# A change to a kernel

A Trainium2 kernel in raw Bass. Each change is traced through the code before it is run; then its result is given, and at the end why.

## The inputs

From the reference program:

~~~python
D_MODEL = 2048
BATCH = 1
SEQ = 256
DEPTH = 1
DIFF_HEADS = 8
DIFF_HEAD_DIM = 64
DIFF_V_DIM = 2 * DIFF_HEAD_DIM
DIFF_WIDTH = DIFF_HEADS * DIFF_V_DIM
SWA_Q_HEADS = 16
SWA_KV_HEADS = 4
SWA_GROUP = SWA_Q_HEADS // SWA_KV_HEADS
SWA_HEAD_DIM = 64
SWA_WIDTH = SWA_Q_HEADS * SWA_HEAD_DIM
SWA_KV_WIDTH = SWA_KV_HEADS * SWA_HEAD_DIM
WINDOW = 128
Q_BLOCK = 128
D_FF = 5504
NORM_EPS = 1e-6
N_BRANCHES = 2
NEG_INF = -1e30
COL_SIZES = (DIFF_WIDTH, DIFF_WIDTH, DIFF_WIDTH, SWA_WIDTH, SWA_KV_WIDTH, SWA_KV_WIDTH, N_BRANCHES * D_MODEL)
IN_COLS = DIFF_WIDTH * 3 + SWA_WIDTH + 2 * SWA_KV_WIDTH + N_BRANCHES * D_MODEL
kernel_name = "hybrid_diffattn_swa_sink_gated_macaron"
_drawn_inputs = setup_inputs
def setup_inputs(seed: int = 0) -> dict:
    key = jax.random.key(seed)
    ks = jax.random.split(key, 20)
    f32 = jnp.float32
    def w(k, shape, fan_in):
        return jax.random.normal(k, shape, f32) * (fan_in ** -0.5)
    def gain(k, dim):
        return 1.0 + 0.02 * jax.random.normal(k, (DEPTH, dim), f32)
    return {
        "x": jax.random.normal(ks[0], (BATCH, SEQ, D_MODEL), f32),
        "ffn1_norm_pre": gain(ks[1], D_MODEL),
        "ffn1_w_in": w(ks[2], (DEPTH, D_MODEL, 2 * D_FF), D_MODEL),
        "ffn1_w_out": w(ks[3], (DEPTH, D_FF, D_MODEL), D_FF),
        "ffn1_norm_post": gain(ks[4], D_MODEL),
        "mix_norm_pre": gain(ks[5], D_MODEL),
        "w_in": w(ks[6], (DEPTH, D_MODEL, IN_COLS), D_MODEL),
        "diff_lambda": 0.1 * jax.random.normal(ks[7], (DEPTH, 4, DIFF_HEAD_DIM), f32),
        "diff_subln": gain(ks[8], DIFF_V_DIM),
        "swa_sinks": 0.5 * jax.random.normal(ks[9], (DEPTH, SWA_Q_HEADS), f32),
        "w_branch_diff": w(ks[10], (DEPTH, DIFF_WIDTH, D_MODEL), DIFF_WIDTH),
        "w_branch_swa": w(ks[11], (DEPTH, SWA_WIDTH, D_MODEL), SWA_WIDTH),
        "w_out": w(ks[12], (DEPTH, D_MODEL, D_MODEL), D_MODEL),
        "mix_norm_post": gain(ks[13], D_MODEL),
        "ffn2_norm_pre": gain(ks[14], D_MODEL),
        "ffn2_w_in": w(ks[15], (DEPTH, D_MODEL, 2 * D_FF), D_MODEL),
        "ffn2_w_out": w(ks[16], (DEPTH, D_FF, D_MODEL), D_FF),
        "ffn2_norm_post": gain(ks[17], D_MODEL),
    }
def setup_inputs(seed=0):
    import zlib
    import numpy as np
    out = dict(_drawn_inputs(seed))
    spreads = {}
    factors = {'ffn1_norm_pre': 3.036,
     'ffn1_norm_post': 4.606,
     'diff_subln': 11.218,
     'swa_sinks': 17.708,
     'mix_norm_post': 10.917,
     'ffn2_norm_pre': 18.579,
     'ffn2_norm_post': 117.278}
    for name, (base, spread) in spreads.items():
        noise = np.random.default_rng([zlib.crc32(name.encode()), seed]).standard_normal(out[name].shape)
        drawn = base * np.exp(spread * noise) if base else spread * noise
        out[name] = __import__('jax').numpy.asarray(drawn.astype(out[name].dtype))
    for name, factor in factors.items():
        out[name] = (out[name] * factor).astype(out[name].dtype)
    return out
~~~

## The kernel

This version passes the check below. Parts that the changes do not touch are left out, as marked.

~~~python
from contextlib import ExitStack
import numpy as np
import concourse.bass as bass
from concourse import mybir
F32 = mybir.dt.float32
F32R = mybir.dt.float32r
BF16 = mybir.dt.bfloat16
ALU = mybir.AluOpType
ACT = mybir.ActivationFunctionType
AX = mybir.AxisListType
P = 128
CW = 512
D_MODEL, SEQ, D_FF = 2048, 256, 5504
MT = SEQ // P
KT = D_MODEL // P
FT = D_FF // P
HEADS, HD = 8, 64
# ... lines 18 to 22 left out
MASKED = 1e34
SUBS = 8
NG = D_MODEL // CW
PAIRS = D_FF // CW
TAIL = D_FF - PAIRS * CW
OUT_GROUPS = [3] * 5 + [4] * 7
assert sum(OUT_GROUPS) == FT
# ... lines 30 to 43 stand in the diff
PC_BC = PC_A + 2 * (PAIRS + 1)
PC_QK = PC_BC + 8
PC_SK = PC_QK + 12
PC_O = PC_SK + 2
PC_D = PC_O + 8
PC_EF = PC_D + 2 * NG
PC_F = PC_EF + 8
NO_SPLIT = 14
PC_PRE, SKIP_PRE = [PC_START, PC_BC, PC_EF], [0, 0, NO_SPLIT]
SC_START, SC_BC, SC_O, SC_EF = 0, 8, 16, 20
U_B = PAIRS + 1
# ... lines 55 to 60 left out
R_PRE = [0, 2, 12]
R_POST = [1, 11, 13]
R_HEAD = 3
ROOTS = 14
ROOT_STEPS = [(n, m) for n in range(ROOTS) for m in ((0, 1) if n in R_POST else (None,))]
def root_count(n, m=None):
    return ROOT_STEPS.index((n, m)) + 1
SKEW = 4
PIECES = [(0, 0), (1, 0), (0, 1), (1, 1), (2, 0), (2, 1), (3, 0), (3, 1)]
UPDATES = [0, 1, 4, 6, 2, 3, 5, 7]
Q_X, Q_Y, Q_O = [0, 16, 48], [8, 40, 56], 24
FULL_SUBS = [[2 * j, 2 * j + 1] for j in range(SUBS)]
ATT_CHUNKS = GATE_CHUNKS + 1
# ... lines 74 to 86 left out
def layer_kernel(nc, x, ffn1_norm_pre, ffn1_w_in, ffn1_w_out, ffn1_norm_post, mix_norm_pre, w_in,
                 diff_lambda, diff_subln, swa_sinks, w_branch_diff, w_branch_swa, w_out,
                 mix_norm_post, ffn2_norm_pre, ffn2_w_in, ffn2_w_out, ffn2_norm_post, out):
    with ExitStack() as ctx:
        base = (nc.sbuf_base + 31) // 32 * 32
        place = [base]
        def region(words):
            at = place[0]
            place[0] += 4 * words
            return at
        def sb(name, shape, dt, at):
            return nc.alloc_sbuf_tensor_at(name, shape, dt, offset=at)
        HALF = KT * P
        r_x = region(MT * D_MODEL)
        r_h = region(4 * HALF)
        r_act = region(2 * FT * SEQ)
# ... lines 103 to 107 left out
        h_hi = [sb(f"h_hi{m}", [P, KT, P], F32R, r_h + 8 * m * HALF) for m in range(MT)]
        h_lo = [sb(f"h_lo{m}", [P, KT, P], F32R, r_h + 8 * m * HALF + 4 * HALF) for m in range(MT)]
        y = [sb(f"y{m}", [P, D_MODEL], F32, r_h + 8 * m * HALF) for m in range(MT)]
        gain = sb("gain", [P, D_MODEL], F32, r_h + 12 * HALF)
        a_hi = sb("a_hi", [P, FT, SEQ], F32R, r_act)
        a_lo = sb("a_lo", [P, FT, SEQ], F32R, r_act + 4 * FT * SEQ)
        at = r_act
        qk = sb("qk", [P, 24, SEQ], F32, at)
        skt = sb("skt", [P, KV_HEADS, SEQ], F32, at + 4 * 24 * SEQ)
        dv = sb("dv", [P, MT, WIDTH], F32, at + 4 * 28 * SEQ)
        sv = sb("sv", [P, MT, KV_HEADS * HD], F32, at + 4 * 36 * SEQ)
        gates = sb("gates", [P, MT, 2 * D_MODEL], F32, at + 4 * 38 * SEQ)
# ... lines 120 to 125 stand in the diff
        w_hi = sb("w_hi", [P, 4, 2, CW], F32R, r_hi)
        w_lo = sb("w_lo", [P, 4, 2, CW], F32R, r_lo)
        stage = sb("stage", [P, MT, CW], F32, r_stage)
        ident = sb("ident", [P, P], F32, region(P))
        dist = sb("dist", [P, 2, 3 * P], F32, region(6 * P))
        junk = sb("junk", [P, CW], BF16, region(CW // 2))
        rows = sb("rows", [P, 2, P], F32, r_act)
        cols = sb("cols", [P, 3 * KT + 1], F32, region(56))
        lamp = sb("lamp", [P, 4, HD], F32, r_act + 8 * P)
        lprod = sb("lprod", [P, 2, HD], F32, r_act + 8 * P + 16 * HD)
# ... lines 136 to 141 left out
        half = sb("half", [P, 2], F32, region(8))
# ... lines 143 to 147 left out
        root = sb("root", [P, ROOTS, MT], F32, region(32))
# ... lines 149 to 156 left out
        ctx.enter_context(nc.sbuf_tensor("arena", [P, (place[0] - base) // 4], F32))
        acc = ctx.enter_context(nc.psum_tensor("acc", [P, 2, MT, CW], F32))
        tp = ctx.enter_context(nc.psum_tensor("tp", [P, 4, CW], F32))
        def sem(name):
            return ctx.enter_context(nc.semaphore(name))
# ... lines 162 to 166 left out
        raw_in = [sem(f"raw_in{s}") for s in range(4)]
# ... lines 168 to 171 left out
        hi_ready = sem("hi_ready")
        lo_ready = sem("lo_ready")
        multiplied = sem("multiplied")
        tile0_done = sem("tile0_done")
        acc_free = [sem("acc_free0"), sem("acc_free1")]
        turned = sem("turned")
        scaled = sem("scaled")
        piece_hi = sem("piece_hi")
        piece_out = sem("piece_out")
# ... lines 181 to 183 left out
        root_ready = sem("root_ready")
        cols_turned = sem("cols_turned")
        cols_copied = sem("cols_copied")
# ... lines 187 to 192 left out
        nmax_ready = sem("nmax_ready")
        exp_ready = sem("exp_ready")
        mixed = sem("mixed")
        p_turned = sem("p_turned")
        p_copied = sem("p_copied")
        pv_done = sem("pv_done")
# ... lines 199 to 208 stand in the diff
        out_d = out[0].rearrange("(m p) n -> p m n", p=P)
        block = ctx.enter_context(nc.Block())
        @block.sync
        def _(sp):
            def load(b8, j, w, row, tiles, col, width):
                if not (isinstance(b8, int) and 4 * b8 + j < 4):
                    sp.wait_ge(lo_ready, b8 * 8 + (2 * j - 6))
                src = w[row:row + tiles * P, bass.ds(col, width)].rearrange("(k p) n -> p k n", p=P)
                sp.dma_start(raw[:, j % 4, 0:tiles, 0:width], src).then_inc(raw_in[j % 4], 16)
            def chunk(b8, w, col, width=CW):
# ... lines 219 to 232 stand in the diff
                    for j, tiles in enumerate(OUT_GROUPS):
                        load(b8 + 3 * n, j, w, row * P, tiles, n * CW, CW)
                        row += tiles
            def load_x(q):
                sp.dma_start(xs[:, :, q * CW:(q + 1) * CW], x_d[:, :, q * CW:(q + 1) * CW]).then_inc(x_in[q], 16)
            load_x(0)
            for g in range(2):
                for h, landed in ((0, raw_in[g]), (1, odd_in[g])):
                    row = (4 * g + 2 * h) * P
                    src = w1_in[row:row + 2 * P, 0:CW].rearrange("(k p) n -> p k n", p=P)
                    sp.dma_start(raw[:, g, 2 * h:2 * h + 2, :], src).then_inc(landed, 16)
                load_x(g + 1)
            load(A8, 2, w1_in, 8 * P, 4, 0, CW)
# ... lines 246 to 250 left out
            sp.dma_start(rows[2 * KT:2 * KT + 1, 1, :], diff_subln[0:1, :]).then_inc(late_rows_in, 16)
            sp.dma_start(lamp[:], diff_lambda.rearrange("a b c -> a (b c)").partition_broadcast(P))\
                .then_inc(small_in, 16)
            sp.dma_start(sink[:], swa_sinks[0:1, :].partition_broadcast(P)).then_inc(small_in, 16)
# ... lines 255 to 282 left out
            def link(ins):
                steps[0] += 1
                ins.then_inc(gp_step, 1)
                gp.wait_ge(gp_step, steps[0])
# ... lines 287 to 310 left out
        def _(pe):
            def chunk(b8, par, lhs, subs, width=CW, before=None, at=0, skew=()):
                def products(j, m):
                    if before and (j, m) in before:
                        before[j, m]()
                    if m == 0:
                        if before and j in before:
                            before[j]()
                        pe.wait_ge(lo_ready, b8 * 8 + (at + j + 1))
                    for t, k in enumerate(subs[j]):
                        first = j == 0 and t == 0
                        last = j == len(subs) - 1 and t == len(subs[j]) - 1
                        s = (at + j) % 4
                        wh, wl = w_hi[:, s, t, 0:width], w_lo[:, s, t, 0:width]
                        xh, xl = lhs(k, m)
                        o = acc[:, par, m, 0:width]
                        nc.tensor.matmul(o, xh, wh, start=first, stop=False)
                        nc.tensor.matmul(o, xh, wl, start=False, stop=False)
                        mm = nc.tensor.matmul(o, xl, wh, start=False, stop=last)
                    if m == 1:
                        mm.then_inc(multiplied, 1)
                    elif j == len(subs) - 1 and j in skew and skew[0] > 0:
                        mm.then_inc(tile0_done, 1)
                order = [(j, m) for j in range(len(subs)) if j not in skew for m in range(MT)]
                run = [(j, m) for m in range(MT) for j in skew]
                if skew and skew[0] == 0:
                    order = run + order
                else:
                    order += run
                for j, m in order:
                    products(j, m)
            def from_h(k, m):
                return h_hi[m][:, k, :], h_lo[m][:, k, :]
# ... lines 344 to 347 left out
            def turn(src, b, tiles):
                for t in range(tiles):
                    mm = nc.tensor.transpose(tp[:, b, t * P:(t + 1) * P], src(t), ident[:])
                mm.then_inc(turned, 1)
            def turn_stage(pieces, tiles=4):
                pe.wait_ge(piece_out, pieces)
                for m in range(MT):
                    turn(lambda t: stage[:, m, t * P:(t + 1) * P], m, tiles)
            def boundary(pc, ready, src):
                def piece(i):
                    q, m = PIECES[i]
                    ready(i)
                    if i >= 4:
                        pe.wait_ge(piece_out, pc + i - 3)
                    elif pc:
                        pe.wait_ge(piece_out, pc)
                    turn(lambda t: src(4 * q + t, m), bank(i), 4)
                def have(n):
                    pe.wait_ge(piece_out, pc + n)
# ... lines 367 to 372 left out
                else:
                    start = {(0, 0): lambda: (piece(0), have(1)), (1, 0): lambda: piece(1),
                             (2, 0): lambda: (pe.wait_ge(cols_copied, 1), piece(2), piece(3), have(2)),
                             (0, 1): lambda: have(3)}
                return first_two, {
                        **start,
                        (1, 1): lambda: (piece(4), piece(5)), (2, 1): lambda: have(4),
                        (3, 1): lambda: (piece(6), piece(7)),
                        (4, 0): lambda: have(5), (4, 1): lambda: have(6),
                        (6, 0): lambda: have(7), (6, 1): lambda: have(8)}
# ... lines 383 to 404 stand in the diff
                    turn_stage(pc + 2 * PAIRS, TAIL // P)
                return hook
            def down(b8, uses, lhs, subs, pieces, turn_last=None, turn_first=None):
                def two(t, hook):
                    for par in range(2):
                        pe.wait_ge(acc_free[par], 2 * (uses[par] + t))
                        late = {len(subs) - (3 if len(subs) > 8 else 2): lambda: pe.wait_ge(piece_out, pieces)}
                        if hook and par == 0:
                            late[2] = hook
                        if turn_first and par and t:
                            late[len(subs) - 2, 1] = turn_first
                        chunk(b8 + (2 * t + par) * (len(subs) // 8), par, lhs, subs, before=late,
                              skew=range(len(subs) - SKEW, len(subs)) if par and t else ())
                two(0, turn_last)
                two(1, None)
            def turn_rows(group, n, b):
                nc.tensor.transpose(tp[:, b, 0:n], rows[0:n, group, :], ident[0:n, 0:n]).then_inc(cols_turned, 1)
# ... lines 422 to 436 left out
            def turn_qk(c, par, i):
                def hook():
                    pe.wait_ge(acc_free[par], 2 * (U_C + i + 1))
                    turn_stage(PC_QK + 2 * c)
# ... lines 441 to 505 left out
                def hook():
                    if q == 0:
                        pe.wait_ge(o_scaled, HEADS)
                        pe.wait_ge(score_read, UNITS)
                    elif q == 1:
                        pe.wait_ge(o_read, UNITS)
                    for m in range(MT):
                        if q >= 2:
                            pe.wait_ge(piece_out, PC_O + 2 * q + m - 3)
                        turn(lambda t: o_tile(4 * q + t, m), bank(2 * q + m), 4)
# ... lines 516 to 518 left out
            for g in range(ATT_CHUNKS):
                c = QKV_CHUNKS - 1 + g
                pe.wait_ge(acc_free[c % 2], 2 * (U_C + c // 2))
                chunk(C8 + c, c % 2, from_h, FULL_SUBS, before=chunk_hooks(hooks, g),
                      skew=range(SUBS - SKEW, SUBS) if g == ATT_CHUNKS - 1 else ())
            def branch(n, first, second, skew=()):
                for par, hk in ((0, first), (1, second)):
                    if not (skew and par == 0):
                        pe.wait_ge(acc_free[par], 2 * (U_D[par] + n))
                    chunk(D8 + n, par, from_h, FULL_SUBS[4 * par:4 * par + 4], before=hk, at=4 * par,
                          skew=() if par else skew)
            def turn_z(n):
                def hook():
                    pe.wait_ge(z_ready, 2 * n)
                    turn_stage(PC_D + 2 * (n - 1))
# ... lines 534 to 546 left out
        def _(act):
            def split(b8, j):
# ... lines 549 to 552 left out
                if s % 2 == 0:
                    act.wait_ge(raw_in[g % 4], b8 * 16 + 16 * (g // 4 + 1))
                elif isinstance(b8, int) and 8 * b8 + s in (1, 3):
                    act.wait_ge(odd_in[g], 16)
                if not (isinstance(b8, int) and 8 * b8 + s < 4):
                    act.wait_ge(multiplied, b8 * 8 + (s - 3))
                nc.scalar.activation(w_hi[:, s % 4], raw[:, g % 4, s % 2 * 2:s % 2 * 2 + 2], ACT.Copy)\
                    .then_inc(hi_ready, 1)
            def steps(b8, n, before=None):
                for j in range(n):
# ... lines 563 to 568 stand in the diff
                for m in range(MT):
                    nc.scalar.activation(dst(m), tp[:, m, 0:tiles * P], ACT.Copy).then_inc(piece_hi, 1)
            def piece_parts(sc0):
                def take(*pieces):
                    for i in pieces:
                        q, m = PIECES[i]
                        act.wait_ge(scaled, sc0 + i + 1)
                        nc.scalar.activation(h_hi[m][:, 4 * q:4 * q + 4, :], stage[:, i % 2, :], ACT.Copy)\
# ... lines 577 to 582 left out
            def square(n, src, total):
                if not (isinstance(n, int) and n == 0):
                    act.wait_ge(squared, n)
                nc.scalar.activation(junk[:, 0:src.shape[-1]], src, ACT.Square, accum_out=total)\
                    .then_inc(squared, 1)
            def square_x(k):
                def hook():
                    for m in range(MT):
                        for q in range(NG):
                            if k == 0:
                                act.wait_ge(x_in[q], 16)
# ... lines 594 to 616 stand in the diff
                        5: lambda: plain_hi(lambda m: a_hi[:, 4 * PAIRS:4 * PAIRS + n, m * P:(m + 1) * P], n)}
            def down(b8, units, k, g_d, after, first=None):
                act.wait_ge(multiplied, 8 * b8)
                act.dma_start(gain[:], g_d[0:1, :].partition_broadcast(P)).then_inc(gain_in, 16)
                def square_y(n, m):
                    square(Q_Y[k] + 2 * n + m, acc[:, n % 2, m, :], ssq[:, m, n:n + 1])
                subs = 8 * units
                for n in range(NG - 1):
                    n8 = b8 + n * units
                    steps(n8, subs, first if n == 0 else None)
                    act.wait_ge(multiplied, (n8 + units) * 8)
# ... lines 628 to 633 left out
                def tile1():
                    act.wait_ge(multiplied, (n8 + units) * 8)
# ... lines 636 to 648 left out
            def to_stage(par, c):
                act.wait_ge(turned, PC_QK + 2 * c)
                act.wait_ge(multiplied, (C8 + c) * 8 + 8)
                for m in range(MT):
                    nc.scalar.activation(stage[:, m, :], acc[:, par, m, :], ACT.Copy,
                                         scale=root[:, R_PRE[1], m:m + 1]).then_inc(acc_free[par], 1)
# ... lines 655 to 700 left out
                def hook():
                    act.wait_ge(multiplied, 8 * D8 - 4 if q < 2 else 8 * D8)
                    for m in range(MT):
                        if q >= 2:
                            act.wait_ge(turned, PC_O + 2 * q + m + 1)
                            src = tp[:, bank(2 * q + m), :]
                        else:
                            act.wait_ge(scaled, SC_O + 2 * q + m + 1)
                            src = stage[:, m, :]
                        nc.scalar.activation(h_hi[m][:, 4 * q:4 * q + 4, :], src, ACT.Copy).then_inc(piece_hi, 1)
# ... lines 711 to 718 left out
            for g in range(ATT_CHUNKS):
# ... lines 720 to 724 left out
                for m in range(MT):
# ... lines 726 to 733 left out
                    nc.scalar.activation(sv[:, m, :], acc[:, 0, m, KW:2 * KW], ACT.Copy,
                                         scale=root[:, rs, m:m + 1]).then_inc(acc_free[0], 1)
            def sigmoids(n):
                def hook():
                    for m in range(MT):
                        for side in range(2):
                            g = gates[:, m, bass.ds(side * D_MODEL + n * CW, CW)]
                            nc.scalar.activation(g, g, ACT.Sigmoid).then_inc(sig_ready, 1)
# ... lines 742 to 747 left out
            with act.Fori(1, NG) as n:
                steps(D8 + n, 8, {2: sigmoids(n), 5: await_turned(PC_D + 2 * (n - 1)),
# ... lines 750 to 754 left out
        def _(dve):
            chain = [0]
            def link(ins):
                chain[0] += 1
                ins.then_inc(dve_step, 1)
                dve.wait_ge(dve_step, chain[0])
            def split(b8, j):
                s = j + LEAD
                if isinstance(b8, int) and 8 * b8 + s >= TOTAL_SUBS:
                    return
                g = s // 2
                dve.wait_ge(hi_ready, b8 * 8 + (s + 1))
                nc.vector.tensor_tensor(w_lo[:, s % 4], raw[:, g % 4, s % 2 * 2:s % 2 * 2 + 2],
                                        w_hi[:, s % 4].bitcast(F32), ALU.subtract).then_inc(lo_ready, 1)
            def steps(b8, n, before=None):
                for j in range(n):
# ... lines 771 to 776 stand in the diff
                    nc.vector.tensor_tensor(lo(m), tp[:, m, 0:tiles * P].rearrange("p (t n) -> p t n", n=P),
                                            hi(m).bitcast(F32), ALU.subtract).then_inc(piece_out, 1)
            def pieces_of(pc, skip, order, gains):
                def scale(*pieces):
                    for i in pieces:
                        q, m = order[i]
                        if gains(q) is None:
                            continue
                        dve.wait_ge(turned, pc + i + 1)
                        if i >= 2:
                            dve.wait_ge(piece_out, pc + i - 1)
                        nc.vector.tensor_tensor(stage[:, i % 2, :].rearrange("p (t n) -> p t n", n=P),
                                                tp[:, bank(i), :].rearrange("p (t n) -> p t n", n=P), gains(q),
                                                ALU.mult).then_inc(scaled, 1)
                def lo(*pieces):
                    for i in pieces:
                        q, m = order[i]
                        dve.wait_ge(piece_hi, pc - skip + i + 1)
                        src = stage[:, i % 2, :] if gains(q) is not None else tp[:, bank(i), :]
                        nc.vector.tensor_tensor(h_lo[m][:, 4 * q:4 * q + 4, :], src.rearrange("p (t n) -> p t n", n=P),
                                                h_hi[m][:, 4 * q:4 * q + 4, :].bitcast(F32),
                                                ALU.subtract).then_inc(piece_out, 1)
                return scale, lo
            def boundary(k):
                scale, lo = pieces_of(PC_PRE[k], SKIP_PRE[k], PIECES, pre_gain(k))
# ... lines 802 to 806 left out
            def variance(n, total, width, factor=1.0, ms=slice(0, MT)):
                nc.vector.tensor_scalar(var[:, n, ms], total, 1.0 / (width * factor ** 2), EPS / factor ** 2,
                                        ALU.mult, ALU.add).then_inc(var_ready, 1)
            def pre_norm(k):
                def hook():
                    dve.wait_ge(squared, Q_X[k] + 8)
                    link(nc.vector.tensor_reduce(ssum[:], ssx[:], AX.X, ALU.add))
                    variance(R_PRE[k], ssum[:], D_MODEL)
                return hook
            def residual(k):
                def update(*pieces):
                    for i in pieces:
                        q, m = (i % NG, i // NG) if k == 2 else PIECES[i]
                        dve.wait_ge(root_ready, root_count(R_POST[k], m))
                        dve.wait_ge(acc_free[1], last_y(k, m))
                        c = slice(q * CW, (q + 1) * CW)
                        nc.vector.scalar_tensor_tensor(out=xs[:, m, c], in0=y[m][:, c],
                                                       scalar=root[:, R_POST[k], m:m + 1], in1=xs[:, m, c],
# ... lines 825 to 848 stand in the diff
                                            lambda m: a_hi[:, 4 * PAIRS:4 * PAIRS + n, m * P:(m + 1) * P],
                                            lambda m: a_lo[:, 4 * PAIRS:4 * PAIRS + n, m * P:(m + 1) * P], n)}
            def down(b8, units, k, factor, first=None):
                def take_y(n, m):
                    dve.wait_ge(squared, Q_Y[k] + 2 * n + m + 1)
                    nc.vector.tensor_tensor(y[m][:, n * CW:(n + 1) * CW], acc[:, n % 2, m, :],
                                            gain[:, n * CW:(n + 1) * CW], ALU.mult).then_inc(acc_free[n % 2], 1)
                def post_var(m):
                    dve.wait_ge(squared, Q_Y[k] + 2 * (NG - 1) + m + 1)
                    link(nc.vector.tensor_reduce(ssum[:, m:m + 1], ssq[:, m, :], AX.X, ALU.add))
# ... lines 859 to 867 left out
                at = subs - SKEW + 1
# ... lines 869 to 874 left out
                scale, lo = pieces_of(PC_PRE[k + 1], SKIP_PRE[k + 1], PIECES, pre_gain(k + 1))
# ... lines 876 to 912 left out
                def hook():
                    for m in range(MT):
                        dve.wait_ge(turned, PC_QK + 2 * c + m + 1)
                        nc.vector.tensor_scalar(qk[:, bass.ds(4 * c, 4), m * P:(m + 1) * P],
                                                tp[:, m, :].rearrange("p (t n) -> p t n", n=P),
                                                qk_factor[:, bass.ds(i, 1)], None, ALU.mult).then_inc(piece_out, 1)
# ... lines 919 to 1053 left out
def kernel(**inputs):
# ... lines 1055 to 1058 left out
    for name in _INS:
        a = np.ascontiguousarray(inputs[name])
        arrays[f"in_{name}"] = a
        args.append(nc.dram_tensor(f"in_{name}", a.shape, mybir.dt.from_np(a.dtype), kind="ExternalInput").ap())
# ... lines 1063 to 1066 left out
~~~

## The check

Each version is built for the chip and then run in the instruction-level simulator with its race detector on. The run must end, and the outputs must be finite and agree with the reference within bounds. A version can fail by a data race, a semaphore race, a deadlock, NaN or inf, wrong values, a read of memory that it has not written, or a refusal by the build. The simulator fills memory that was never written with NaN and refuses most reads of bytes that still belong to an earlier tile.

## Change 1, to the kernel above

~~~diff
--- before.py
+++ after.py
@@ -30,14 +30,41 @@
 QKV_LOOPS, QKV_CHUNKS, GATE_CHUNKS = 3, 9, 8
 UNITS = 16
 LEAD = 3
+FAST = 2
+FAST_PAIRS = range(1, 9)
+STD, CROSS, CORNER, SHARED = range(4)
+def pair_slots(i):
+    gate = [(STD, g) for g in range(4)]
+    up = [(STD, 0), (STD, 1), (STD, 2), (STD, 3)]
+    if i in FAST_PAIRS:
+        gate = [(STD, 1), (CROSS, 0), (STD, 2), (STD, 3)]
+        up = [(STD, 1), (CORNER, 0), (STD, 2), (STD, 3)]
+    if i + 1 in FAST_PAIRS:
+        up = up[:2] + [(SHARED, 0), up[2], (SHARED, 1), up[3]]
+    return gate, up
+GATE_AT, UP_AT, FFN_SUBS = [], [], []
+for _i in range(PAIRS + 1):
+    for _at, _slots in zip((GATE_AT, UP_AT), pair_slots(_i)):
+        _at.append(len(FFN_SUBS))
+        FFN_SUBS += [(_kind, _arg, _half) for _kind, _arg in _slots for _half in range(2)]
+GATE_AT.append(len(FFN_SUBS))
+assert len(FFN_SUBS) % 8 == 0
+FFN8 = len(FFN_SUBS) // 8
+def kind_of(r):
+    return FFN_SUBS[r] if 0 <= r < len(FFN_SUBS) else (STD, 0, r % 2)
+def sums_count(k, r):
+    made = [kind == CROSS or (kind == SHARED and half == 0) for kind, arg, half in FFN_SUBS]
+    return k * sum(made) + sum(made[:r + 1])
+def fast_count(k, i):
+    return len(FAST_PAIRS) * k + len([f for f in FAST_PAIRS if f < i])
 A8 = 0
-B8 = A8 + 2 * (PAIRS + 1)
+B8 = A8 + FFN8
 C8 = B8 + NG * 3
 G8 = C8 + QKV_CHUNKS
 D8 = G8 + GATE_CHUNKS
 E8 = D8 + NG
 F8 = E8 + NG
-H8 = F8 + 2 * (PAIRS + 1)
+H8 = F8 + FFN8
 TOTAL_SUBS = 8 * (H8 + NG * 3)
 PC_START = 0
 PC_A = PC_START + 8
@@ -120,6 +147,21 @@
         sc = sb("sc", [P, 2, 2, 3 * P], F32, at + 4 * 70 * SEQ)
         pt = sb("pt", [P, 2, 2, 3 * P], F32, at + 4 * 76 * SEQ)
         assert 82 * SEQ <= 2 * FT * SEQ
+        spare = 4 * (FAST_PAIRS[-1]) * SEQ
+        at = r_act + 4 * spare
+        comb_hi = sb("comb_hi", [P, 4, FAST, P], F32R, at)
+        t2 = sb("t2", [P, FAST, CW], F32, at + 16 * FAST * P)
+        rejoined = sb("rejoined", [P, MT, 2 * FAST, P], F32, at + 16 * FAST * P)
+        assert 4 * FAST * P + FAST * CW <= FT * SEQ - spare
+        at += 4 * FT * SEQ
+        comb_lo = sb("comb_lo", [P, 4, FAST, P], F32R, at)
+        comb = sb("comb", [P, 4, FAST, P], F32, at + 16 * FAST * P)
+        gate_fix = sb("gate_fix", [P, MT, CW], F32, at + 16 * FAST * P)
+        assert 4 * FAST * P + max(MT * CW, 4 * FAST * P) <= FT * SEQ - spare
+        up_fix = [sb(f"up_fix{m}", [P, CW], F32, r_act + 4 * (spare + m * FT * SEQ) + 16 * FAST * P + 4 * MT * CW)
+                  for m in range(MT)]
+        assert 4 * FAST * P + (MT + 1) * CW <= FT * SEQ - spare
+        at = r_act
         z_hi = sb("z_hi", [P, KT, SEQ], F32R, at)
         z_lo = sb("z_lo", [P, KT, SEQ], F32R, at + 4 * KT * SEQ)
         raw = sb("raw", [P, 4, 4, CW], F32, r_raw)
@@ -199,10 +241,21 @@
         o_read = sem("o_read")
         o_scaled = sem("o_scaled")
         dve_step = sem("dve_step")
+        corner_in = [sem(f"corner_in{q}") for q in range(FAST)]
+        sums_ready = sem("sums_ready")
+        combined = sem("combined")
+        comb_hi_ready = sem("comb_hi_ready")
+        comb_ready = sem("comb_ready")
+        shared_copied = sem("shared_copied")
+        shared_read = sem("shared_read")
+        gated = sem("gated")
+        stage_ready = sem("stage_ready")
         def last_y(k, m, par=1):
             return 2 * ([U_C] * 2, U_F, [U_H[0] + 2, U_H[1] + 2])[k][par] - 1 + m
         def bank(i):
             return (i + 2) % 4
+        def up_banks(i):
+            return [acc[:, 1, m, :] if i % 2 == 0 else tp[:, 2 + m, :] for m in range(MT)]
         w1_in, w1_out = ffn1_w_in[0], ffn1_w_out[0]
         w2_in, w2_out = ffn2_w_in[0], ffn2_w_out[0]
         x_d = x[0].rearrange("(m p) n -> p m n", p=P)
@@ -219,14 +272,29 @@
                 for j in range(4):
                     load(b8, j, w, j * 4 * P, 4, col, width)
             def gate_up(b8, w, begun=False):
-                def pair(i, width):
-                    if not begun or not isinstance(i, int) or i > 0:
-                        chunk(b8 + 2 * i, w, i * CW, width)
-                    chunk(b8 + 2 * i + 1, w, D_FF + i * CW, width)
-                pair(0, CW)
-                with sp.Fori(1, PAIRS) as i:
-                    pair(i, CW)
-                pair(PAIRS, TAIL)
+                def odd_tiles(j, col):
+                    sp.wait_ge(lo_ready, 2 * j - 6)
+                    src = w[0:2 * FAST * P, col:col + CW].rearrange("(k two p) n -> p k two n", two=2, p=P)
+                    sp.dma_start(raw[:, j % 4, 0:4:2, :], src[:, :, 1, :]).then_inc(raw_in[j % 4], 16)
+                def three_blocks(j, q, i):
+                    sp.wait_ge(lo_ready, 2 * j - 6)
+                    src = w[2 * q * P:(2 * q + 1) * P, :].rearrange("p (g n) -> p g n", g=2)
+                    sp.dma_start(raw[:, j % 4, 0:2, :], src[:, :, i * CW:(i + 1) * CW]).then_inc(raw_in[j % 4], 16)
+                    src = w[(2 * q + 1) * P:(2 * q + 2) * P, D_FF + i * CW:D_FF + (i + 1) * CW]
+                    sp.dma_start(raw[:, j % 4, 2, :], src).then_inc(corner_in[q], 16)
+                for i in range(PAIRS + 1):
+                    width = CW if i < PAIRS else TAIL
+                    for side, first in enumerate((GATE_AT[i], UP_AT[i])):
+                        if begun and i == side == 0:
+                            continue
+                        for j, (kind, arg) in enumerate(pair_slots(i)[side]):
+                            j += 4 * b8 + first // 2
+                            if kind == STD:
+                                load(0, j, w, arg * 4 * P, 4, side * D_FF + i * CW, width)
+                            elif kind == SHARED:
+                                three_blocks(j, arg, i + 1)
+                            else:
+                                odd_tiles(j, side * D_FF + i * CW)
             def hidden_out(b8, w):
                 with sp.Fori(0, NG) as n:
                     row = 0
@@ -383,22 +451,72 @@
             def x_tile(k, m):
                 return xs[:, m, k * P:(k + 1) * P]
             def gate_up(b8, pc, uses, hooks):
-                def pair(i, width, gate_hooks, skew=()):
-                    if not isinstance(i, int) or uses[0] + i > 0:
-                        pe.wait_ge(acc_free[0], 2 * (uses[0] + i))
-                    chunk(b8 + 2 * i, 0, from_h, FULL_SUBS, width, gate_hooks, skew=skew)
-                    if not isinstance(i, int) or uses[1] + i > 0:
+                k = 0 if b8 == A8 else 1
+                gate_bank = [acc[:, 0, m, :] for m in range(MT)]
+                def turn_last(i):
+                    if i - 1 in FAST_PAIRS:
+                        pe.wait_ge(stage_ready, 2 * fast_count(k, i))
+                    else:
                         pe.wait_ge(acc_free[1], 2 * (uses[1] + i))
-                    chunk(b8 + 2 * i + 1, 1, from_h, FULL_SUBS, width)
-                def turn_last(i):
-                    def hook():
+                    turn_stage(pc + 2 * (i - 1))
+                def block(o, x, s, t, width, first, last):
+                    wh, wl = w_hi[:, s % 4, t, 0:width], w_lo[:, s % 4, t, 0:width]
+                    nc.tensor.matmul(o[:, 0:width], x[0], wh, start=first, stop=False)
+                    nc.tensor.matmul(o[:, 0:width], x[0], wl, start=False, stop=False)
+                    return nc.tensor.matmul(o[:, 0:width], x[1], wh, start=False, stop=last)
+                def from_comb(c, q):
+                    return comb_hi[:, c, q, :], comb_lo[:, c, q, :]
+                def side(i, at, slots, banks, shared_banks, before):
+                    width = CW if i < PAIRS else TAIL
+                    n = 2 * len(slots)
+                    for j in range(n):
+                        kind, arg, half = kind_of(at + j)
+                        s = 8 * b8 + at + j
+                        if j in before:
+                            before[j]()
+                        pe.wait_ge(lo_ready, s + 1)
+                        if kind == STD:
+                            for m in range(MT):
+                                for t in range(2):
+                                    mm = block(banks[m], from_h(4 * arg + 2 * half + t, m), s, t, width,
+                                               j == t == 0, j == n - 1 and t == 1)
+                        elif kind == CROSS:
+                            for m in range(MT):
+                                mm = block(banks[m], from_h(2 * half + 1, m), s, m, CW, False, False)
+                        elif kind == CORNER:
+                            mm = block(banks[0], from_comb(3, half), s, 0, CW, False, False)
+                        elif half == 0:
+                            block(gate_bank[0], from_h(2 * arg, 0), s, 0, CW, arg == 0, arg == FAST - 1)
+                            mm = block(shared_banks[0], from_comb(0, arg), s, 1, CW, arg == 0, arg == FAST - 1)
+                        else:
+                            block(gate_bank[1], from_comb(2, arg), s, 0, CW, arg == 0, arg == FAST - 1)
+                            mm = block(shared_banks[1], from_comb(1, arg), s, 1, CW, arg == 0, arg == FAST - 1)
+                        mm.then_inc(multiplied, 1)
+                def begin_shared(i):
+                    pe.wait_ge(acc_free[0], 2 * (uses[0] + i + 1))
+                    if i == 0:
+                        pe.wait_ge(comb_ready, k + 1)
+                        pe.wait_ge(cols_copied, 2)
+                    if uses[1] + i > 0:
                         pe.wait_ge(acc_free[1], 2 * (uses[1] + i))
-                        turn_stage(pc + 2 * (i - 1))
-                    return hook
-                pair(0, CW, hooks, range(SKEW))
-                with pe.Fori(1, PAIRS) as i:
-                    pair(i, CW, {1: turn_last(i)})
-                pair(PAIRS, TAIL, {1: turn_last(PAIRS)})
+                if uses[0] > 0:
+                    pe.wait_ge(acc_free[0], 2 * uses[0])
+                chunk(b8, 0, from_h, FULL_SUBS, CW, hooks, skew=range(SKEW))
+                for i in range(PAIRS + 1):
+                    gate, up = pair_slots(i)
+                    if i:
+                        if i in FAST_PAIRS:
+                            pe.wait_ge(shared_copied, 2 * fast_count(k, i + 1))
+                        else:
+                            pe.wait_ge(acc_free[0], 2 * (uses[0] + i))
+                        side(i, GATE_AT[i], gate, gate_bank, None, {1: lambda: turn_last(i)})
+                    if i in FAST_PAIRS:
+                        pe.wait_ge(shared_read, fast_count(k, i + 1))
+                    elif uses[1] + i > 0:
+                        pe.wait_ge(acc_free[1], 2 * (uses[1] + i))
+                    begun = up.index((SHARED, 0)) if (SHARED, 0) in up else None
+                    side(i, UP_AT[i], up, up_banks(i), up_banks(i + 1),
+                         {2 * begun: lambda: begin_shared(i)} if begun else {})
             def turn_tail(pc, uses):
                 def hook():
                     pe.wait_ge(acc_free[1], 2 * (uses[1] + PAIRS + 1))
@@ -563,6 +681,25 @@
                     if before and j in before:
                         before[j]()
                     split(b8, j)
+            def ffn_split(b8, k, p):
+                s = 8 * b8 + p + LEAD
+                g = s // 2
+                kind, arg, half = kind_of(p + LEAD)
+                if s % 2 == 0:
+                    act.wait_ge(raw_in[g % 4], 16 * (g // 4 + 1))
+                if kind in (CROSS, SHARED):
+                    act.wait_ge(sums_ready, sums_count(k, p + LEAD))
+                act.wait_ge(multiplied, s - 3)
+                if kind == SHARED and half == 1:
+                    nc.scalar.activation(t2[:, arg, :], raw[:, g % 4, 3, :], ACT.Copy)
+                n = 1 if kind == CORNER else 2
+                nc.scalar.activation(w_hi[:, s % 4, 0:n], raw[:, g % 4, s % 2 * 2:s % 2 * 2 + n], ACT.Copy)\
+                    .then_inc(hi_ready, 1)
+            def ffn_steps(b8, k, first, n, before):
+                for j in range(n):
+                    if j in before:
+                        before[j]()
+                    ffn_split(b8, k, first + j)
             def await_turned(pc):
                 return lambda: act.wait_ge(turned, pc + 2)
             def plain_hi(dst, tiles=4):
@@ -594,23 +731,40 @@
                             square(Q_X[k] + m * NG + q, xs[:, m, q * CW:(q + 1) * CW], ssx[:, m, q:q + 1])
                 return hook
             def gate_up(b8, pc, uses, k, hooks):
-                def pair(i, width, gate_hooks):
-                    steps(b8 + 2 * i, 8, gate_hooks)
-                    if isinstance(i, int) and i == 0:
-                        act.wait_ge(root_ready, root_count(R_PRE[k]))
-                    act.wait_ge(turned, pc + 2 * i)
-                    act.wait_ge(multiplied, (b8 + 2 * i) * 8 + 8)
-                    for m in range(MT):
-                        nc.scalar.activation(stage[:, m, 0:width], acc[:, 0, m, 0:width], ACT.Silu,
-                                             scale=root[:, R_PRE[k], m:m + 1]).then_inc(acc_free[0], 1)
-                    steps(b8 + 2 * i + 1, 8)
+                f = k // 2
                 def last_hi(i):
                     return {4: await_turned(pc + 2 * (i - 1)),
-                            5: lambda: plain_hi(lambda m: a_hi[:, bass.ds(4 * (i - 1), 4), m * P:(m + 1) * P])}
-                pair(0, CW, hooks)
-                with act.Fori(1, PAIRS) as i:
-                    pair(i, CW, last_hi(i))
-                pair(PAIRS, TAIL, last_hi(PAIRS))
+                            5: lambda: plain_hi(lambda m: a_hi[:, 4 * (i - 1):4 * i, m * P:(m + 1) * P])}
+                def round_comb():
+                    act.wait_ge(combined, f + 1)
+                    nc.scalar.activation(comb_hi[:], comb[:], ACT.Copy).then_inc(comb_hi_ready, 1)
+                def copy_shared(i, j):
+                    act.wait_ge(multiplied, 8 * b8 + UP_AT[i] + j)
+                    for m in range(MT):
+                        nc.scalar.activation(gate_fix[:, m, :], acc[:, 0, m, :], ACT.Copy).then_inc(shared_copied, 1)
+                for i in range(PAIRS + 1):
+                    width = CW if i < PAIRS else TAIL
+                    if i == 0:
+                        steps(b8, 8, {**hooks, 7: round_comb})
+                        act.wait_ge(root_ready, root_count(R_PRE[k]))
+                    else:
+                        ffn_steps(b8, f, GATE_AT[i], UP_AT[i] - GATE_AT[i], last_hi(i))
+                    act.wait_ge(turned, pc + 2 * i)
+                    act.wait_ge(multiplied, 8 * b8 + UP_AT[i])
+                    for m in range(MT):
+                        if i in FAST_PAIRS:
+                            act.wait_ge(acc_free[0], 2 * (uses[0] + i) + m + 1)
+                            nc.scalar.activation(stage[:, m, :], gate_fix[:, m, :], ACT.Silu,
+                                                 scale=root[:, R_PRE[k], m:m + 1]).then_inc(gated, 1)
+                        else:
+                            nc.scalar.activation(stage[:, m, 0:width], acc[:, 0, m, 0:width], ACT.Silu,
+                                                 scale=root[:, R_PRE[k], m:m + 1]).then_inc(acc_free[0], 1)
+                    up = pair_slots(i)[1]
+                    before = {}
+                    if (SHARED, FAST - 1) in up:
+                        done = 2 * up.index((SHARED, FAST - 1)) + 2
+                        before[done] = lambda: copy_shared(i, done)
+                    ffn_steps(b8, f, UP_AT[i], GATE_AT[i + 1] - UP_AT[i], before)
             def tail_hi(pc):
                 n = TAIL // P
                 return {4: await_turned(pc + 2 * PAIRS),
@@ -771,6 +925,35 @@
                     if before and j in before:
                         before[j]()
                     split(b8, j)
+            def block_sums(b8, k, r):
+                kind, arg, half = kind_of(r)
+                g = (8 * b8 + r) // 2
+                v = raw[:, g % 4]
+                if kind == CROSS:
+                    if half == 0:
+                        dve.wait_ge(raw_in[g % 4], 16 * (g // 4 + 1))
+                    nc.vector.tensor_tensor(v[:, 2 * half + 1, :], v[:, 2 * half, :], t2[:, half, :],
+                                            ALU.add).then_inc(sums_ready, 1)
+                elif kind == SHARED and half == 0:
+                    uses = [i for i in FAST_PAIRS if UP_AT[i - 1] < r]
+                    dve.wait_ge(raw_in[g % 4], 16 * (g // 4 + 1))
+                    dve.wait_ge(corner_in[arg], 16 * (len(FAST_PAIRS) * k + len(uses)))
+                    link(nc.vector.tensor_tensor(v[:, 2, :], v[:, 2, :], v[:, 1, :], ALU.add))
+                    nc.vector.tensor_tensor(v[:, 1:4:2, :], v[:, 0:1, :].to_broadcast([P, 2, CW]), v[:, 1:3, :],
+                                            ALU.add).then_inc(sums_ready, 1)
+            def ffn_split(b8, k, p):
+                s = 8 * b8 + p + LEAD
+                g = s // 2
+                block_sums(b8, k, p + LEAD + 1)
+                n = 1 if kind_of(p + LEAD)[0] == CORNER else 2
+                dve.wait_ge(hi_ready, s + 1)
+                nc.vector.tensor_tensor(w_lo[:, s % 4, 0:n], raw[:, g % 4, s % 2 * 2:s % 2 * 2 + n],
+                                        w_hi[:, s % 4, 0:n].bitcast(F32), ALU.subtract).then_inc(lo_ready, 1)
+            def ffn_steps(b8, k, first, n, before):
+                for j in range(n):
+                    if j in before:
+                        before[j]()
+                    ffn_split(b8, k, first + j)
             def plain_lo(pc, skip, hi, lo, tiles=4):
                 for m in range(MT):
                     dve.wait_ge(piece_hi, pc - skip + m + 1)
@@ -825,24 +1008,78 @@
                                                        op0=ALU.mult, op1=ALU.add).then_inc(x_new, 1)
                 return update
             def gate_up(b8, pc, skip, uses, k, hooks):
-                def pair(i, width, gate_hooks):
-                    steps(b8 + 2 * i, 8, gate_hooks)
-                    steps(b8 + 2 * i + 1, 8)
-                    dve.wait_ge(multiplied, (b8 + 2 * i) * 8 + 16)
+                f = k // 2
+                def last_lo(i):
+                    return lambda: plain_lo(pc + 2 * (i - 1), skip,
+                                            lambda m: a_hi[:, 4 * (i - 1):4 * i, m * P:(m + 1) * P],
+                                            lambda m: a_lo[:, 4 * (i - 1):4 * i, m * P:(m + 1) * P])
+                def combine():
+                    dve.wait_ge(piece_out, PC_PRE[k] + 4)
+                    n = 2 * FAST
+                    for m in range(MT):
+                        ins = nc.vector.tensor_tensor(rejoined[:, m], h_hi[m][:, 0:n, :].bitcast(F32),
+                                                      h_lo[m][:, 0:n, :].bitcast(F32), ALU.add)
+                    link(ins)
+                    even = [rejoined[:, m, 0:n:2, :] for m in range(MT)]
+                    odd = [rejoined[:, m, 1:n:2, :] for m in range(MT)]
+                    nc.vector.tensor_tensor(comb[:, 2], even[0], even[1], ALU.subtract)
+                    link(nc.vector.tensor_tensor(comb[:, 0], even[1], odd[1], ALU.subtract))
+                    link(nc.vector.tensor_tensor(comb[:, 1], even[0], comb[:, 0], ALU.subtract))
+                    nc.vector.tensor_tensor(comb[:, 3], odd[0], comb[:, 1], ALU.subtract).then_inc(combined, 1)
+                def comb_rest():
+                    dve.wait_ge(comb_hi_ready, f + 1)
+                    nc.vector.tensor_tensor(comb_lo[:], comb[:], comb_hi[:].bitcast(F32),
+                                            ALU.subtract).then_inc(comb_ready, 1)
+                def fixes(i):
+                    v = up_banks(i)
+                    def p1_p6():
+                        dve.wait_ge(shared_copied, 2 * fast_count(f, i + 1))
+                        if fast_count(f, i):
+                            dve.wait_ge(stage_ready, 2 * fast_count(f, i))
+                        link(nc.vector.tensor_tensor(up_fix[1][:], gate_fix[:, 0], v[1], ALU.subtract))
+                    def with_p7():
+                        nc.vector.tensor_tensor(up_fix[0][:], v[0], up_fix[1][:], ALU.subtract)
+                        link(nc.vector.tensor_tensor(gate_fix[:, 1], gate_fix[:, 1], up_fix[1][:], ALU.add))
+                    def last():
+                        nc.vector.tensor_tensor(up_fix[1][:], v[0], gate_fix[:, 1],
+                                                ALU.subtract).then_inc(shared_read, 1)
+                    return {1: p1_p6, 2: with_p7, 3: last}
+                def gate_out(i):
+                    def hook():
+                        dve.wait_ge(multiplied, 8 * b8 + UP_AT[i])
+                        for m in range(MT):
+                            nc.vector.tensor_tensor(gate_fix[:, m], gate_fix[:, m], acc[:, 0, m, :],
+                                                    ALU.add).then_inc(acc_free[0], 1)
+                    return hook
+                for i in range(PAIRS + 1):
+                    width = CW if i < PAIRS else TAIL
+                    if i == 0:
+                        steps(b8, 8, {**hooks, 5: combine})
+                    else:
+                        ffn_steps(b8, f, GATE_AT[i], UP_AT[i] - GATE_AT[i],
+                                  {**(fixes(i) if i in FAST_PAIRS else {}), 4: last_lo(i)})
+                    before = {0: comb_rest} if i == 0 else {0: gate_out(i)} if i in FAST_PAIRS else {}
+                    ffn_steps(b8, f, UP_AT[i], GATE_AT[i + 1] - UP_AT[i], before)
+                    dve.wait_ge(multiplied, 8 * b8 + GATE_AT[i + 1])
+                    if i in FAST_PAIRS:
+                        dve.wait_ge(shared_read, fast_count(f, i + 1))
+                        dve.wait_ge(gated, 2 * fast_count(f, i + 1))
+                        for m, bank_m in enumerate(up_banks(i)):
+                            nc.vector.tensor_tensor(up_fix[m][:], up_fix[m][:], bank_m,
+                                                    ALU.add).then_inc(acc_free[1], 1)
+                        for m in range(MT):
+                            dve.wait_ge(acc_free[1], 2 * (uses[1] + i) + m + 1)
+                            nc.vector.scalar_tensor_tensor(out=stage[:, m, :], in0=up_fix[m][:],
+                                                           scalar=root[:, R_PRE[k], m:m + 1],
+                                                           in1=stage[:, m, :],
+                                                           op0=ALU.mult, op1=ALU.mult).then_inc(stage_ready, 1)
+                        continue
                     dve.wait_ge(acc_free[0], 2 * (uses[0] + i + 1))
-                    for m in range(MT):
-                        nc.vector.scalar_tensor_tensor(out=stage[:, m, 0:width], in0=acc[:, 1, m, 0:width],
+                    for m, bank_m in enumerate(up_banks(i)):
+                        nc.vector.scalar_tensor_tensor(out=stage[:, m, 0:width], in0=bank_m[:, 0:width],
                                                        scalar=root[:, R_PRE[k], m:m + 1],
                                                        in1=stage[:, m, 0:width],
                                                        op0=ALU.mult, op1=ALU.mult).then_inc(acc_free[1], 1)
-                def last_lo(i):
-                    return lambda: plain_lo(pc + 2 * (i - 1), skip,
-                                            lambda m: a_hi[:, bass.ds(4 * (i - 1), 4), m * P:(m + 1) * P],
-                                            lambda m: a_lo[:, bass.ds(4 * (i - 1), 4), m * P:(m + 1) * P])
-                pair(0, CW, hooks)
-                with dve.Fori(1, PAIRS) as i:
-                    pair(i, CW, {4: last_lo(i)})
-                pair(PAIRS, TAIL, {4: last_lo(PAIRS)})
             def tail_lo(pc, skip):
                 n = TAIL // P
                 return {5: lambda: plain_lo(pc + 2 * PAIRS, skip,
~~~

### Trace

1. Hunks in order.
 - Constants: `FAST`, `FAST_PAIRS`, slot kinds, `GATE_AT`/`UP_AT`/`FFN_SUBS`, counters, `FFN8`.
 - SBUF: `comb*`, `t2`, `rejoined`, `gate_fix`, `up_fix` inside `r_act`.
 - Nine semaphore names, `up_banks` (acc bank 1 or tp 2,3).
 - SP: loads unrolled, with `odd_tiles` and `three_blocks`.
 - PE: `side` with CROSS, CORNER, SHARED.
 - ACT: `ffn_split`, `round_comb`, `copy_shared`, new Silu source.
 - DVE: `block_sums`, `combine`, `fixes`, `gate_out`, new pair end.

2. Counts. PAIRS=10, TAIL=384. Pairs 0..7 have 4+6 slots, 20 subs each. Pairs 8, 9, 10 have 16 each. The total is 208, so `FFN8`=26 and the assert holds. GATE_AT = 0,20,...,160,176,192,208; UP_AT = 8,28,...,148,168,184,200.

3. Is the algebra right? Let A11,A12 be the m=0 even and odd tiles and A21,A22 the m=1 ones; B columns are gate and up.
 - `three_blocks` gives raw0=B11, raw1=B12, raw2=B22. The sums give raw1=B11+B12, raw2=B12+B22, raw3=B11+B12+B22.
 - comb0=A21-A22, comb1=A11-A21+A22, comb2=A11-A21, comb3=A12-comb1.
 - With S1=comb0, S2=-comb1, T2=raw3, the shared banks hold -P5 and -P6, and the gate banks P1 and P7.
 - `p1_p6` forms P1+P6; `with_p7` forms up_fix0 = -P5-P1-P6 and gate_fix1 = P1+P6+P7; `last` forms up_fix1 = -P5-P1-P6-P7.
 - CROSS adds A12·B21 to m=0 and A22·(B21+T2) to m=1; CORNER adds comb3·B22 to up m=0.

 Check on up m=1, coefficient of B11: -(A21-A22)-(A11-A21)-A11+(A11-A21+A22)... The P5 part is comb0·(B11+B12) with a plus sign, since v0 = -P5 = comb0·raw1. So B11 gets (A21-A22) - A11 + (A11-A21+A22) - (A11-A21) = A21-A11... 

4. That sum leaves a remainder, so it is redone. up_fix1 = v0 - gate_fix1, with gate_fix1 = P7 + (P1 - v1), v1 = comb1·raw3, P7 = comb2·raw2. raw2 has no B11. So B11 gets comb0 - A11 + comb1 = 0. B12 gets comb0 - comb2 + comb1 = A11-(A11-A21) = A21. B22 gets comb1 - comb2 = A22. Up m=1 is right; step 3's term was mistaken.
 Up m=0: v0-(P1-v1): B11 gives 0, B12 gives comb0+comb1 = A11, B22 gives comb1, plus CORNER comb3 = A12. Right.
 Gate m=1: P7+P1-v1+A22(B21+T2): B11: A11-comb1+A22 = A21; B12: comb2-comb1+A22 = 0; B22 likewise 0; B21: A22. Right. Gate m=0 is P1+P2.

5. Do the new tensors overlap live ones? spare = 8192 words, a_hi tile 32. comb_hi is tiles 32-35, t2/rejoined 36-39, up_fix0 40-41; the a_lo side mirrors this with comb_lo, comb/gate_fix, up_fix1. Pair 8's a_hi goes to tiles 32-35 at gate 9, after `await_turned`: turned follows, on PE, all CORNER matmuls. Tiles 36-39 are written in pair 10, after t2 and gate_fix are finished. z_hi and z_lo end at word 8192. comb is overwritten by gate_fix only after `comb_ready`, which PE awaits in `begin_shared(0)`. rejoined gives way to t2 after `sums_ready`, later on DVE than `combine`.

6. Raw ring. Each group raises `raw_in[j % 4]` once, so 16*(g//4+1) holds; the third block uses `corner_in[q]`. `uses` at r=12 is [1], giving 16; at r=32, 32; at r=152, 128; second FFN adds 8. Reuse waits `lo_ready` 2j-6, after both subs of group j-4. odd_tiles writes raw 0 and 2; CORNER reads one tile (n=1), CROSS fills 1 and 3 by sums. No unwritten byte is read there.

7. Lookahead. First special sub is r=12; DVE's first `ffn_split` has p=8, so `block_sums` gets r=12. ACT needs it at p=9. Sums wait for a load that needs lo_ready 2g-6, while DVE has already issued 2g-1. CROSS at GATE+2, GATE+3 is summed at p=GATE-2, GATE-1. ACT waits `sums_count`, which counts CROSS twice and SHARED once, matching the increments. t2 is read after DVE waited the later `hi_ready`; its rewrite waits for the CROSS sums. In place, `v[:,1:4:2]` writes slot 1 from slot 1 elementwise and slot 3 from slot 2, after `link`.

8. PSUM. `begin_shared(i)` waits acc_free[0] at 2(uses+i+1), so gate i has been read, and acc_free[1] at 2(uses+i). Pair 0 writes shared products in tp 2,3; boundary pieces 4,5 there are covered by have(8) and rows by `cols_copied`. Copying from acc 0 runs while PE writes the up banks; gate i+1 waits `shared_copied` 2, 4, ..., 16. Up i waits `shared_read` i, raised after both banks were read. Start flags fall once per bank (arg==0; j==t==0), and each of the four accumulators has its own bank, so the 2 KiB zero region named in the Trainium skill's PSUM page clears nobody else's bits.

9. Deadlock? Pair 1: DVE `p1_p6` waits ACT copies, issued at up-0 step 10 after multiplied 18. ACT has by then split through s=20, so PE can reach 18. `gate_out` waits multiplied UP_AT, needing lo subs DVE already made; Silu waits acc_free[0] from it. Stage: turn_last waits `stage_ready` 2(i-1) for i=2..9 and acc_free[1] for i=1 and 10, where pairs 0 and 9 raise it. Middle and last trips close.

10. acc_free[0] is raised by ACT (pairs 0, 9, 10) and DVE (1..8). Can they mix? Each gate starts only after PE saw the earlier count, so the increments are ordered.

11. DVE hazards: dependent ops use `link` or waits (`shared_read`, `stage_ready`, acc_free). The Trainium skill's VectorE page says a same-engine read after write needs such a semaphore; up_fix0 is covered by the linked op behind it in FIFO. Each op has one PSUM input at most, and all start at partition 0.

12. `{**hooks, 5: combine}` and `{**hooks, 7: round_comb}` would replace an existing hook with that key. The hook tables are left out, so this stays open. `combine` needs pieces 0..3; PE's have(4) at (2,1) forces those by DVE step 3. Likewise turning `rows` must precede a_hi tile 0, so `cols_copied` 2 belongs to gate 0.

13. Weighing: no fault is seen in the printed lines. The riskiest new access is DVE reading `up_banks` while PE runs ahead, closed by `pe.wait_ge(shared_read, fast_count(k, i + 1))`. The remaining doubt is unseen hook keys and rounding. The forecast is a pass.

Verdict before the run: it passes the check (chance of passing: 84 in 100).

### Result

The version passed the check. It also gave the right result on a Trainium2 chip.

## Why change 1 passed

A near version failed with a data race:

~~~text
RaceCondition: Single-core race (core 0)
WRITE(up_fix1_73) without proper synchronization with prior op READ(up_fix1_73) which is DVE instruction #101, but this WRITE is only synchronized with DVE instructions through #99.
[cut]
~~~

From that version to this one:

~~~diff
--- before.py
+++ after.py
@@ -1035,4 +1035,6 @@
                     def p1_p6():
                         dve.wait_ge(shared_copied, 2 * fast_count(f, i + 1))
+                        if fast_count(f, i):
+                            dve.wait_ge(stage_ready, 2 * fast_count(f, i))
                         link(nc.vector.tensor_tensor(up_fix[1][:], gate_fix[:, 0], v[1], ALU.subtract))
                     def with_p7():
~~~

The easiest place to break is the reuse of `up_fix[1]` between fast pairs. At the end of a fast pair DVE reads it as `in0=up_fix[m][:]` in the op that raises `stage_ready`. In the next pair's gate steps, `p1_p6` overwrites it.

`dve.wait_ge(stage_ready, 2 * fast_count(f, i))` keeps that right. Pair 2 of the first FFN waits for 2, pair 8 for 14. Pair 1 there skips the wait, because no earlier read exists; in the second FFN pair 1 waits for 16. Nothing else on DVE covers the read: `shared_copied` comes from ACT after earlier matmuls, `turn_last` waits for `stage_ready` on PE only, and `last_lo` comes at step 4, after `p1_p6` at step 1.

The near version lacked just those two lines. Its message gives a WRITE of `up_fix1_73` against a READ by DVE #101, ordered only through #99. The writer is unnamed; the likely pair is `p1_p6` against the `stage_ready` op for m=1.

The deciding rule, from message and code: DVE queue order did not count as order for this overwrite. The skill's VectorE page demands a semaphore for read-after-write. The near version on a chip: not run.

The trace in hindsight. The forecast was right. Step 11 came nearest, listing `stage_ready` among the DVE waits, but it never followed `up_fix[1]` into the next pair. Step 13 ranked the `up_banks` reads and `shared_read` as riskiest, whereas the near version broke on `up_fix1`.

Step 3 is false in "- (A11-A21)" for B11: raw2 is B12+B22, so P7 holds no B11 and the coefficient is 0, as step 4 corrects. The counts in steps 2, 5, 6, 7 and 9 recompute.

Step 12 rested on left-out hook tables, and "by DVE step 3" was a guess. The pass settles the hook-key and rounding doubts for the tested inputs.

To carry over. When DVE reuses one SBUF scratch tile across unrolled iterations, find the last DVE read of the previous iteration and, before the overwrite, a DVE wait that covers this read (here the one on the semaphore that it raises) or an explicit drain; a wait for it on another engine need not reach DVE in time.
